# A change to a kernel

A Trainium2 kernel in raw Bass. Each change is traced through the code before it is run; then its result is given, and at the end why.

## The inputs

From the reference program:

~~~python
D_MODEL = 1024
BATCH = 1
SEQ = 1024
DEPTH = 1
DEC_BATCH = 8
DEC_SEQ = 1
PAST_LEN = 2048
PAGE_SIZE = 128
N_HEADS_NSA = 8
HEAD_DIM = 64
N_KV_HEADS = 2
GQA_GROUP = N_HEADS_NSA // N_KV_HEADS
CMP_BLOCK = 32
CMP_STRIDE = 16
CMP_HIDDEN = 256
SEL_BLOCK = 64
SEL_TOPK = 16
WINDOW = 512
N_BRANCH = 3
HG_HEADS = 4
HG_DK = 128
HG_DV = 128
HG_CHUNK = 32
NSA_WIDTH = N_HEADS_NSA * HEAD_DIM
HG_WIDTH = HG_HEADS * HG_DK
HG_VWIDTH = HG_HEADS * HG_DV
MIX_WIDTH = NSA_WIDTH + HG_VWIDTH
KV_WIDTH = 2 * N_KV_HEADS * HEAD_DIM
IN_SPLITS = (NSA_WIDTH, KV_WIDTH, KV_WIDTH, KV_WIDTH, N_BRANCH * N_HEADS_NSA,
             HG_WIDTH, HG_WIDTH, HG_VWIDTH, HG_VWIDTH)
IN_WIDTH = sum(IN_SPLITS)
D_FF = -(-8 * D_MODEL // (3 * 256)) * 256
D_PLE = 256
SEL_QBLOCK = 64
WIN_QBLOCK = 128
SCALE = HEAD_DIM ** -0.5
NEG_INF = -1e30
FORCED_SCORE = 1e9
EPS = 1e-6
kernel_name = "nsa_hgrn2_parallel_heads_decode_step"
~~~

The reference program's inputs, by name, type and shape:

~~~text
x_prompt: float32 [1, 1024, 1024]
x_sample: float32 [8, 1, 1024]
cache_kv_cmp: float32 [1, 160, 128, 2, 2, 64]
cache_kv_slc: float32 [1, 160, 128, 2, 2, 64]
state_kv_win: float32 [1, 8, 512, 2, 2, 64]
state_hgrn: float32 [1, 8, 4, 128, 128]
page_table: int32 [8, 16]
p_prompt: float32 [1, 1, 1024, 256]
p_sample: float32 [1, 8, 1, 256]
norm_mix: float32 [1, 1024]
w_in: float32 [1, 1024, 3352]
cmp_pos: float32 [1, 2, 32, 64]
cmp_w1: float32 [1, 2, 2048, 256]
cmp_w2: float32 [1, 2, 256, 64]
hg_lb: float32 [2, 512]
norm_nsa_out: float32 [1, 512]
norm_hg_out: float32 [1, 512]
w_out: float32 [1, 1024, 1024]
norm_ffn: float32 [1, 1024]
w_gate_up: float32 [1, 1024, 5632]
w_down: float32 [1, 2816, 1024]
norm_ple: float32 [1, 1024]
w_ple_gate: float32 [1, 1024, 1024]
w_ple_proj: float32 [1, 256, 1024]
norm_final: float32 [1024]
~~~

## The kernel

This version passes the check below. Parts that the changes do not touch are left out, as marked.

~~~python
from contextlib import ExitStack
import concourse.bass as bass
import concourse.mybir as mybir
from concourse.alu_op_type import AluOpType as ALU
import numpy as np
ACT = mybir.ActivationFunctionType
F32 = mybir.dt.float32
I32 = mybir.dt.int32
F32R = mybir.dt.float32r
AX = mybir.AxisListType
P = 128
SEQ, DEC = 1024, 8
T = SEQ + DEC
GROUPS = 3
# ... lines 15 to 32 left out
V_MIX, V_NSA, V_HG, V_FFN, V_PLE, V_FINAL, V_LB, V_EPS = 0, 8, 12, 16, 24, 32, 40, 48
V_HEAD0, V_HEAD1, V_COLS = 49, 50, 51
class Chain:
    def __init__(self, engine, semaphore, count=0):
        self.engine, self.semaphore, self.count = engine, semaphore, count
    def __call__(self, instruction):
        instruction.then_inc(self.semaphore, 1)
        self.count = self.count + 1
# ... lines 41 to 65 left out
def load_and_split(nc, m):
    with ExitStack() as stack:
# ... lines 68 to 95 left out
        def _(act):
# ... lines 97 to 104 left out
            following.make_high(act)
        @block.vector
        def _(dve):
            nc.vector.memset(m.total[:], 0.0).then_inc(added[0], 1)
            for c in range(KC):
# ... lines 110 to 114 left out
                if c % 2 == 0:
                    dve.wait_ge(squared, c + 1)
                    dve.wait_ge(added[0], c // 2 + 1)
                    nc.vector.tensor_tensor(m.total[:], m.total[:], squares[:, 0], ALU.add).then_inc(added[0], 1)
# ... lines 119 to 121 left out
            nc.vector.tensor_tensor(m.total[:], m.total[:], odd_total[:], ALU.add)
# ... lines 123 to 129 left out
class NormFactor:
    def __init__(self, nc, m, sem, name, banks):
        self.nc, self.m, self.banks = nc, m, banks
        self.mean_ready = sem(f"{name}_mean_ready")
        self.root_ready = sem(f"{name}_root_ready")
        self.ready = sem(f"{name}_factor_ready")
    def mean(self, pe):
        for g in range(GROUPS):
            self.nc.tensor.matmul(self.banks[g][:, 0:G], self.m.mean_weights[:], self.m.total[:, cols(g)],
                                  start=True, stop=True).then_inc(self.mean_ready, 1)
    def root(self, act):
        for g in range(GROUPS):
            act.wait_ge(self.mean_ready, g + 1)
            self.nc.scalar.activation(self.m.scale[:, cols(g)], self.banks[g][:, 0:G], ACT.Sqrt,
                                      bias=self.m.vectors[:, V_EPS:V_EPS + 1]).then_inc(self.root_ready, 1)
    def invert(self, dve):
        for g in range(GROUPS):
            dve.wait_ge(self.root_ready, g + 1)
# ... lines 148 to 150 left out
def final_norm(nc, m):
    with ExitStack() as stack:
        sem = phase(nc, stack)
        result = stack.enter_context(nc.sbuf_tensor("result", [P, KC, T], F32))
        factor = NormFactor(nc, m, sem, "final", m.bank[0:3])
# ... lines 156 to 158 left out
        def _(pe):
            factor.mean(pe)
        @block.scalar
        def _(act):
            factor.root(act)
        @block.vector
        def _(dve):
            factor.invert(dve)
# ... lines 167 to 184 left out
class FirstWeights:
# ... lines 186 to 195 left out
    def make_high(self, act):
        n = self.weights.counts[0]
        act.wait_ge(self.arrived[0], 16)
        self.nc.scalar.activation(self.buffers.high[:, 0, 0:n], self.buffers.raw[:, 0, 0:n],
                                  ACT.Copy).then_inc(self.high_ready, 1)
    def make_low(self, dve):
        n = self.weights.counts[0]
        dve.wait_ge(self.high_ready, 1)
        self.nc.vector.tensor_tensor(self.buffers.low[:, 0, 0:n], self.buffers.raw[:, 0, 0:n],
                                     self.buffers.high[:, 0, 0:n].bitcast(F32), ALU.subtract)
class SplitWeights:
    def __init__(self, nc, sem, name, buffers, weights, primed=False, following=None):
        self.nc, self.weights, self.primed, self.following = nc, weights, primed, following
        self.raw, self.high, self.low = buffers.raw, buffers.high, buffers.low
        self.arrived = [sem(f"{name}_arrived{s}") for s in range(2)]
        self.high_ready = [sem(f"{name}_high_ready{s}") for s in range(2)]
        self.ready = [sem(f"{name}_split_ready{s}") for s in range(2)]
        self.done = [sem(f"{name}_product_done{s}") for s in range(2)]
    def load_all(self, sp, turns):
        def load(weights, turn, s):
            sp.dma_start(self.raw[:, s, 0:weights.counts[s]], weights.source(turn, s)).then_inc(self.arrived[s], 16)
        for s in range(2):
            if self.primed:
                sp.sem_inc(self.arrived[s], 16)
            else:
                load(self.weights, 0, s)
        with sp.Fori(1, turns) as i:
            for s in range(2):
                sp.wait_ge(self.ready[s], i)
                load(self.weights, i, s)
        if self.following:
            for s in range(2):
                sp.wait_ge(self.ready[s], turns)
                load(self.following, 0, s)
            sp.wait_ge(self.arrived[1], 16 * (turns + 1))
    def make_high(self, act, turn, s, first=False, last=False):
        if first and self.primed and s == 0:
            act.sem_inc(self.high_ready[s], 1)
            return
        if last and (s == 1 or not self.following):
            return
        n = (self.following if last else self.weights).counts[s]
        act.wait_ge(self.arrived[s], turn * 16 + 16)
        if not first:
            act.wait_ge(self.done[s], turn * GROUPS)
        self.nc.scalar.activation(self.high[:, s, 0:n], self.raw[:, s, 0:n], ACT.Copy).then_inc(self.high_ready[s], 1)
    def make_low(self, dve, turn, s, first=False, last=False):
        if first and self.primed and s == 0:
            dve.sem_inc(self.ready[s], 1)
            return
        if last and (s == 1 or not self.following):
            return
        n = (self.following if last else self.weights).counts[s]
        dve.wait_ge(self.high_ready[s], turn + 1)
        self.nc.vector.tensor_tensor(self.low[:, s, 0:n], self.raw[:, s, 0:n], self.high[:, s, 0:n].bitcast(F32),
                                     ALU.subtract).then_inc(self.ready[s], 1)
    def product(self, out, s, source, g):
        high, low = source
        n = self.weights.counts[s]
        for k in range(n):
            self.nc.tensor.matmul(out, self.high[:, s, k], high[:, k, cols(g)], start=k == 0, stop=False)
            self.nc.tensor.matmul(out, self.high[:, s, k], low[:, k, cols(g)], start=False, stop=False)
            last = self.nc.tensor.matmul(out, self.low[:, s, k], high[:, k, cols(g)], start=False, stop=k == n - 1)
        return last.then_inc(self.done[s], 1)
def turns_but_last(engine, turns, work):
    with engine.Fori(0, turns - 1) as i:
        work(i, False)
    work(turns - 1, True)
def feature_weights(m, first):
    return Weights(lambda i, s: m.dram["w_feature"][i * 2 + (first + s)], (KC, KC))
def project_features(nc, m, name, first, targets, norm=False, decode=False):
    with ExitStack() as stack:
        sem = phase(nc, stack)
        w = SplitWeights(nc, sem, name, m.buffers, feature_weights(m, first), primed=True)
        banks_free = [sem(f"{name}_banks_free{s}") for s in range(2)]
        factor = NormFactor(nc, m, sem, name, (m.bank[6], m.bank[7], m.bank[5]))
        tokens_mean, tokens_root = sem(f"{name}_tokens_mean"), sem(f"{name}_tokens_root")
        tokens_ready = sem(f"{name}_tokens_ready")
        finished = sem(f"{name}_finished")
        recurrence = DecodeRecurrence(nc, m, stack, sem) if decode else None
        block = stack.enter_context(nc.Block())
        turns = 2 * len(targets)
        @block.sync
        def _(sp):
            w.load_all(sp, turns)
        @block.tensor
# ... lines 282 to 298 stand in the diff
                        if decode and g == 0:
                            recurrence.spread(pe, i * 2 + s, s)
                    if decode:
                        recurrence.read(pe, i * 2 + s, s)
            if decode:
# ... lines 304 to 318 stand in the diff
            for c in range(4 * len(targets)):
                target, function = targets[c // 4]
                i, s = c // 2, c % 2
                if i + 1 < turns:
                    w.make_high(act, i + 1, s)
                if function is not None:
                    for g in range(GROUPS):
                        act.wait_ge(banks_free[s], (i + 1) * GROUPS + g + 1)
                        nc.scalar.activation(target[:, c % 4, cols(g)], target[:, c % 4, cols(g)],
                                             function).then_inc(finished, 1)
                if decode:
                    recurrence.store(act, c)
                    if 1 <= c < DEC - 1:
                        recurrence.load(act, c + 1)
            if decode:
                recurrence.finish(act)
        @block.vector
        def _(dve):
            for s in range(2):
                dve.sem_inc(banks_free[s], GROUPS)
                w.make_low(dve, 0, s, first=True)
            if norm:
                factor.invert(dve)
                dve.wait_ge(tokens_root, 1)
                nc.vector.reciprocal(m.token_scale[:, 0:8], m.token_scale[:, 0:8])
                nc.vector.reciprocal(m.token_scale[0:DEC, 8:9], m.token_scale[0:DEC, 8:9]).then_inc(tokens_ready, 1)
            if decode:
                recurrence.prepare(dve)
            for c in range(4 * len(targets)):
                target, i, s = targets[c // 4][0], c // 2, c % 2
                if decode:
                    recurrence.stage(dve, c)
                for g in range(GROUPS):
                    dve.wait_ge(w.done[s], i * GROUPS + g + 1)
                    nc.vector.tensor_tensor(target[:, c % 4, cols(g)], m.bank[3 * s + g][:, 0:G], m.scale[:, cols(g)],
                                            ALU.mult).then_inc(banks_free[s], 1)
                    if decode and g == 0:
                        recurrence.update(dve, c)
                if i + 1 < turns:
                    w.make_low(dve, i + 1, s)
def lower_bound(nc, m):
    with ExitStack() as stack:
        sem = phase(nc, stack)
        step_done = sem("lower_step")
        exp_ready = sem("lower_exp")
        block = stack.enter_context(nc.Block())
        a0, a1 = m.vectors[:, V_LB:V_LB + 4], m.vectors[:, V_LB + 4:V_LB + 8]
        lb, rest, top, shifted = m.lower[:, 0:4], m.lower[:, 4:8], m.lower[:, 8:12], m.lower[:, 12:20]
        @block.vector
        def _(dve):
            step = Chain(dve, step_done)
            step(nc.vector.tensor_tensor(top, a0, a1, ALU.max))
            step(nc.vector.tensor_tensor(shifted[:, 0:4], a0, top, ALU.subtract))
            step(nc.vector.tensor_tensor(shifted[:, 4:8], a1, top, ALU.subtract))
            dve.wait_ge(exp_ready, 1)
            step(nc.vector.tensor_tensor(top, shifted[:, 0:4], shifted[:, 4:8], ALU.add))
            step(nc.vector.reciprocal(top, top))
            step(nc.vector.tensor_tensor(lb, shifted[:, 0:4], top, ALU.mult))
            step(nc.vector.tensor_scalar(rest, lb, -1.0, 1.0, ALU.mult, ALU.add))
        @block.scalar
        def _(act):
            act.wait_ge(step_done, 3)
            nc.scalar.activation(shifted, shifted, ACT.Exp).then_inc(exp_ready, 1)
def project_tokens(nc, m, name, groups, keys=(), stores=None):
    with ExitStack() as stack:
        sem = phase(nc, stack)
        raw = stack.enter_context(nc.sbuf_tensor(f"{name}_raw", [P, 2, 512], F32))
        high = stack.enter_context(nc.sbuf_tensor(f"{name}_high", [P, KC, 512], F32R))
        low = stack.enter_context(nc.sbuf_tensor(f"{name}_low", [P, KC, 512], F32R))
        arrived = [sem(f"{name}_arrived{s}") for s in range(2)]
        high_ready = sem(f"{name}_high_ready")
        low_ready = sem(f"{name}_low_ready")
        tile_done = sem(f"{name}_tile_done")
        tile_kept = sem(f"{name}_tile_kept")
        turned = sem(f"{name}_turned")
        keys_kept = sem(f"{name}_keys_kept")
        block = stack.enter_context(nc.Block())
        @block.sync
        def _(sp):
            n = 0
# ... lines 399 to 441 left out
        def _(dve):
# ... lines 443 to 448 left out
            for group, (target, start, width) in enumerate(groups):
                for k in range(KC):
                    make_low(group, k, width)
                for i, (first, count) in enumerate(TILES):
                    dve.wait_ge(tile_done, n + 1)
                    nc.vector.tensor_scalar(target[0:count, i, 0:width], m.bank[n % 6][0:count, 0:width],
                                            m.token_scale[0:count, i:i + 1], None, ALU.mult).then_inc(tile_kept, 1)
# ... lines 456 to 487 left out
def hgrn_prompt(nc, m):
    with ExitStack() as stack:
# ... lines 490 to 535 left out
        def _(act):
# ... lines 537 to 562 left out
            following.make_high(act)
# ... lines 564 to 772 left out
def compress(nc, m, prompt):
    with ExitStack() as stack:
# ... lines 775 to 778 left out
        count = 1 if prompt else DEC
# ... lines 780 to 789 left out
        before = sb("hidden_before", [P, 2, KVH, n_half])
# ... lines 791 to 898 left out
        def _(act):
            act.sem_inc(blocks_kept, 2)
            act.wait_ge(zeroed, 3 if prompt else 1)
            def work(n, slot):
                for u in range(UNITS):
# ... lines 904 to 910 left out
                    nc.scalar.activation(hidden[:, u // 2, u % 2], before[:, u % 2], ACT.Silu,
                                         bias=m.hidden_bias[:, u:u + 1]).then_inc(hidden_ready, 1)
# ... lines 913 to 948 left out
def prompt_attention(nc, m, part, cache):
    with ExitStack() as stack:
# ... lines 951 to 966 left out
        top, bias, total = sb("score_max", [P, 2, 2]), sb("exp_bias", [P, 2, 2]), sb("exp_total", [P, 4, 2])
# ... lines 968 to 1061 left out
        def _(act):
            def copy(to, source):
                return nc.scalar.activation(to, source, ACT.Copy)
            with act.Fori(0, TURNS) as j:
                for n in range(N + 1):
                    if n < N:
# ... lines 1068 to 1071 left out
                        if is_near(n):
                            nc.scalar.activation(probs[:, n % 2, w:w + P], m.pair[n % 2][:, w:w + P], ACT.Exp,
                                                 scale=SCALE, bias=bias[:, n % 2, 1:2],
                                                 accum_out=total[:, n % 4, 1:2])
                        nc.scalar.activation(probs[:, n % 2, 0:w], m.pair[n % 2][:, 0:w], ACT.Exp, scale=SCALE,
                                             bias=bias[:, n % 2, 0:1],
                                             accum_out=total[:, n % 4, 0:1]).then_inc(probs_ready, 1)
# ... lines 1079 to 1099 left out
        def _(dve):
# ... lines 1101 to 1105 left out
            def maximum(j, n):
# ... lines 1107 to 1124 left out
                nc.vector.tensor_scalar(bias[:, n % 2, 0:c], top[:, n % 2, 0:c], -SCALE, None,
# ... lines 1126 to 1131 left out
            def combine(j, n, seen):
# ... lines 1133 to 1136 left out
                nc.vector.reciprocal(coefficient[:, n % 4, 0:c], total[:, n % 4, 0:c]).then_inc(inverse_ready, 1)
# ... lines 1138 to 1183 left out
def decode_scores(nc, m):
    with ExitStack() as stack:
# ... lines 1186 to 1188 left out
        R = ROWS
# ... lines 1190 to 1274 left out
        def _(act):
            act.wait_ge(small_in, 48)
            nc.scalar.activation(gate[:], gate[:], ACT.Sigmoid).then_inc(exp_done, 1)
            for n, scores in enumerate((cmp[:, 0:N_CMP_D], win[:], slc[:])):
                act.wait_ge(bias_ready, n + 1)
                nc.scalar.activation(scores, scores, ACT.Exp, scale=SCALE, bias=small[:, 3 + n:4 + n],
# ... lines 1281 to 1354 left out
def decode_values(nc, m):
    with ExitStack() as stack:
# ... lines 1357 to 1405 left out
        def _(act):
# ... lines 1407 to 1412 left out
            nc.scalar.activation(m.row_sums[:, 0:QT], m.row_sums[:, 0:QT], ACT.Sqrt, scale=1.0 / NSA,
                                 bias=m.vectors[:, V_EPS:V_EPS + 1]).then_inc(rooted, 1)
# ... lines 1415 to 1430 left out
def norm_recurrent(nc, m):
    with ExitStack() as stack:
# ... lines 1433 to 1459 left out
        def _(act):
# ... lines 1461 to 1470 left out
            nc.scalar.activation(sums[:], sums[:], ACT.Sqrt, scale=1.0 / P,
                                 bias=m.vectors[:, V_EPS:V_EPS + 1]).then_inc(rooted, 1)
# ... lines 1473 to 1527 left out
def mix_features(nc, m):
    with ExitStack() as stack:
# ... lines 1530 to 1543 left out
        def _(act):
            nc.scalar.activation(squares[:], m.o_nsa[0:DEC, QT], ACT.Square, accum_out=sums).then_inc(summed, 1)
            act.wait_ge(summed, 1)
            nc.scalar.activation(sums, sums, ACT.Sqrt, scale=1.0 / NSA,
                                 bias=m.vectors[0:DEC, V_EPS:V_EPS + 1]).then_inc(rooted, 1)
# ... lines 1549 to 1594 left out
class NextNorm:
# ... lines 1596 to 1600 left out
    def clear(self, dve):
        self.nc.vector.memset(self.m.total[:], 0.0).then_inc(self.added, 1)
# ... lines 1603 to 1611 left out
    def on_vector(self, dve, c, g):
# ... lines 1613 to 1621 left out
        total = self.m.total[:, cols(g)]
        self.nc.vector.tensor_tensor(total, total, self.squares[:, g], ALU.add).then_inc(self.added, 1)
def add_linear(nc, m, name, weights, source, primed=False, following=None, load=False, norm=None):
    with ExitStack() as stack:
# ... lines 1626 to 1628 left out
        if norm:
            squares = stack.enter_context(nc.sbuf_tensor(f"{name}_squares", [P, GROUPS, G], F32))
            following_norm = NextNorm(nc, m, squares, sem, name, *norm)
# ... lines 1632 to 1647 left out
        def _(act):
            if load:
                act.dma_start(m.h[:], m.dram["x"]).then_inc(residual_in, 16)
            for s in range(2):
                w.make_high(act, 0, s, first=True)
            def work(i, last):
                for s in range(2):
                    w.make_high(act, i + 1, s, last=last)
# ... lines 1656 to 1680 left out
def gated_pair(nc, m, name, weights, sources, turns, function, finish, primed=False, following=None, norm_second=True,
               first_part=True, embedding=False, final=False):
    with ExitStack() as stack:
# ... lines 1684 to 1687 left out
        factor = NormFactor(nc, m, sem, name, (m.bank[6], m.bank[7], m.bank[5]))
# ... lines 1689 to 1705 left out
        def _(pe):
            if first_part:
                factor.mean(pe)
            with pe.Fori(0, turns) as i:
                for s in range(2):
                    pe.wait_ge(w.ready[s], i + 1)
                    if s and first_part:
                        pe.wait_ge(factor.root_ready, GROUPS)
# ... lines 1714 to 1719 left out
        def _(act):
            for s in range(2):
                w.make_high(act, 0, s, first=True)
            if first_part:
                factor.root(act)
# ... lines 1725 to 1727 left out
            def work(i, last):
                w.make_high(act, i + 1, 0, last=last)
# ... lines 1730 to 1736 left out
                w.make_high(act, i + 1, 1, last=last)
# ... lines 1738 to 1743 left out
        def _(dve):
# ... lines 1745 to 1747 left out
            if first_part:
                factor.invert(dve)
# ... lines 1750 to 1792 left out
    first, _ = PARTS[part]
    return Weights(lambda i, s: m.dram["w_gate_up"][i + first, :, s * KC:(s + 1) * KC], (KC, KC))
def down_weights(m, part):
    first, count = PARTS[part]
# ... lines 1797 to 1800 left out
def feed_forward(nc, m):
    def place(tensor):
        return lambda i, g: tensor[:, bass.ds(i, 1), cols(g)].rearrange("p a t -> p (a t)")
    for n, (first, count) in enumerate(PARTS):
        down = down_weights(m, n)
        last = n + 1 == len(PARTS)
# ... lines 1807 to 1809 left out
        add_linear(nc, m, f"down{n}", down, m.xn, primed=True, following=following,
                   norm=(V_PLE, m.normed) if last else None)
# ... lines 1812 to 1816 left out
def layer(nc, d):
    m = Tensors(d)
    with ExitStack() as stack:
# ... lines 1820 to 1822 left out
        m.bank = [psum[:, i * 512:(i + 1) * 512] for i in range(8)]
# ... lines 1824 to 1837 left out
        m.total, m.scale = sb("square_total", [P, T]), sb("token_factor", [P, T])
        with ExitStack() as dense:
            m.normed = tuple(dense.enter_context(nc.sbuf_tensor(f"normed_{part}", [P, KC, T], F32R))
# ... lines 1841 to 1843 left out
            add_linear(nc, m, "out", out_weights(m), m.xn, following=gate_up_weights(m, 0), load=True,
                       norm=(V_FFN, m.normed))
# ... lines 1846 to 1852 left out
def mixers(nc, m, d, start):
    with ExitStack() as stack:
# ... lines 1855 to 1861 left out
        m.total, m.scale = over("x_square_total", [P, T]), over("x_token_factor", [P, T])
        m.token_scale = over("x_token_factor_rows", [P, 9])
# ... lines 1864 to 1866 left out
        with ExitStack() as recurrent:
            m.q_b = recurrent.enter_context(nc.sbuf_tensor("q_b", [P, 4, T], F32))
            m.forget = recurrent.enter_context(nc.sbuf_tensor("forget", [P, 4, T], F32))
            project_features(nc, m, "recurrent", 0, ((m.q_b, ACT.Silu), (m.forget, ACT.Sigmoid)), norm=True)
# ... lines 1871 to 2024 left out
~~~

## The check

Each version is built for the chip and then run in the instruction-level simulator with its race detector on. The run must end, and the outputs must be finite and agree with the reference within bounds. A version can fail by a data race, a semaphore race, a deadlock, NaN or inf, wrong values, a read of memory that it has not written, or a refusal by the build. The simulator fills memory that was never written with NaN and refuses most reads of bytes that still belong to an earlier tile. The race detector takes semaphore waits and drains, with what follows from them, as order. Queue order serves between TensorE's matmuls and transposes, except in the row-tile case below; on another engine it does not order a compute instruction's write after an earlier compute instruction's read, whatever the distance. It also counts as data races, when nothing orders them, two engines on one PSUM bank and 32-partition quadrant, reads included; two matmuls from different row tiles of one tiling mode into one bank and quadrant; and two Pool instructions in which different Q7 cores both read or both write the same 16 partitions, the cores being counted from each operand's start partition. A wait on an engine's compute instruction covers its earlier compute instructions. Most reads of SBUF or PSUM bytes last written under another tensor's name are refused, padding included.

## Change 1, to the kernel above

~~~diff
--- before.py
+++ after.py
@@ -282,17 +282,18 @@
         def _(pe):
             if norm:
                 factor.mean(pe)
-                pe.wait_ge(factor.root_ready, 1)
                 for i, (start, count) in enumerate(TILES):
-                    last = nc.tensor.matmul(m.bank[6][0:count, i:i + 1], m.total[:, start:start + count],
+                    last = nc.tensor.matmul(m.bank[4][0:count, i:i + 1], m.total[:, start:start + count],
                                             m.mean_weights[:, 0:1], start=True, stop=True)
                 last.then_inc(tokens_mean, 1)
-                pe.wait_ge(factor.root_ready, GROUPS)
             if decode:
                 recurrence.add_nothing(pe, first=True)
             with pe.Fori(0, turns) as i:
                 for s in range(2):
                     pe.wait_ge(w.ready[s], i + 1)
+                    if s and norm:
+                        pe.wait_ge(factor.root_ready, GROUPS)
+                        pe.wait_ge(tokens_root, 1)
                     for g in range(GROUPS):
                         pe.wait_ge(banks_free[s], i * GROUPS + (g + 1))
                         w.product(m.bank[3 * s + g][:, 0:G], s, m.xn, g)
@@ -304,15 +305,15 @@
                 recurrence.add_nothing(pe, first=False)
         @block.scalar
         def _(act):
+            for s in range(2):
+                w.make_high(act, 0, s, first=True)
             if norm:
                 factor.root(act)
                 act.wait_ge(tokens_mean, 1)
                 eps = m.vectors[:, V_EPS:V_EPS + 1]
-                nc.scalar.activation(m.token_scale[:, 0:8], m.bank[6][:, 0:8], ACT.Sqrt, bias=eps)
-                nc.scalar.activation(m.token_scale[0:DEC, 8:9], m.bank[6][0:DEC, 8:9], ACT.Sqrt,
+                nc.scalar.activation(m.token_scale[:, 0:8], m.bank[4][:, 0:8], ACT.Sqrt, bias=eps)
+                nc.scalar.activation(m.token_scale[0:DEC, 8:9], m.bank[4][0:DEC, 8:9], ACT.Sqrt,
                                      bias=eps[0:DEC]).then_inc(tokens_root, 1)
-            for s in range(2):
-                w.make_high(act, 0, s, first=True)
             if decode:
                 for b in range(2):
                     recurrence.load(act, b)
~~~

### Trace

1. The diff by hunk.
 - PE: the wait `root_ready >= 1` before the token matmuls goes. The nine [count,1] token outputs move from `m.bank[6]` to `m.bank[4]`. The wait `root_ready >= GROUPS` moves from before the loop to the `s == 1` half, joined by a wait on `tokens_root >= 1`.
 - ACT: the two `make_high(act, 0, s, first=True)` calls move ahead of `factor.root`, and the two token Sqrt reads move to bank 4.

2. Removed `root_ready >= 1`. `NormFactor` receives `(m.bank[6], m.bank[7], m.bank[5])`, so the means for g=0,1,2 sit in banks 6, 7, 5. The old token matmuls rewrote bank 6 and had to follow ACT's first read. Does anything else now need that order? The new outputs go to bank 4, which holds none of the three means. While ACT reads 6, 7 or 5, PE writes 4: different banks, no collision.

3. Bank 4, write then read. Nine matmuls with `start=True` write columns 0..8. The Trainium skill's PSUM page says such a flag clears the bank's bits but not its data, so the earlier columns survive. Columns 0..7 have 128 rows and column 8 has 8. `last.then_inc(tokens_mean, 1)` follows the ninth, and matmuls complete in program order. ACT waits for 1, then reads `[:, 0:8]` and `[0:DEC, 8:9]`: precisely what was written.

4. Bank 4, reuse. Products use `m.bank[3 * s + g]`: s=0 takes 0,1,2; s=1 takes 3,4,5. Bank 4 is s=1, g=1. Can PE write it while ACT still reads token means? For i=0, s=1, PE waits `tokens_root >= 1`; that increment is on the second Sqrt, and a wait on it covers the first. The write is ordered after both.

5. Bank 5 holds the g=2 mean and is s=1, g=2. `root_ready >= GROUPS` stands before the s=1 products. `root` increments once per g, so 3 means all three reads finished. Banks 0..2, now written sooner at s=0, hold neither means nor token sums, and DVE reads them only after `w.done[0]`. That early start meets no reader.

6. Cycle test, turn 0.
 - SP: primed, so `arrived[0]` and `arrived[1]` become 16 without any wait.
 - ACT: s=0 raises `high_ready[0]` to 1; s=1 waits `arrived[1] >= 16`, met, and rounds into `high[:,1]`. Then root waits `mean_ready` 1,2,3.
 - PE: the three means and nine token matmuls are issued with no printed wait before them.
 - DVE: `banks_free[s]` gets 3 each, `ready[0]` = 1; `make_low` s=1 waits `high_ready[1] >= 1`, met before root; then `invert`.
 - PE s=0 needs `ready[0] >= 1` and `banks_free[0] >= 1,2,3`, all met. PE s=1 needs `ready[1] >= 1`, `root_ready >= 3` and `tokens_root >= 1`, none of which needs a product.
 No cycle appears.

7. Later turns. `targets` has two entries, so turns = 4. At i=1, s=0 PE waits `banks_free[0] >= 4,5,6`, supplied by DVE's multiplies for c=0. ACT at c=0 waits `arrived[0] >= 32` and `done[0] >= 3`, from the first s=0 products. At i=3, s=1 the `root_ready` and `tokens_root` waits are constant thresholds already met. Neither semaphore is cleared in the printed lines, and each has only ACT's increments, so no rival increment can meet them.

8. Moved `make_high`. It reads `raw[:,1]` and writes `high[:,1]`. Could the earlier write overtake a reader? The first product reading `high[:,1]` waits `ready[1]`, raised after `make_low`, itself after `high_ready[1]`. The old prefix of ACT waits involved only PE means, which gave no order with the DMA that filled `raw[:,1]`, so no DMA order is lost. The preceding phase's own completion wait is in left-out lines.

9. Scale use. DVE multiplies read `m.scale` after `factor.invert`; its last lines are left out but untouched. The removed PE wait concerned root, not DVE's reciprocal, so no ordering of the reciprocal came through it. `m.total` is only read here, by PE. With products now overlapping root, PE reads weights and `m.xn` while ACT writes `m.scale` and `m.token_scale`; the `over` placements are left out, but scale must live beside both through this phase.

10. Calls with `norm=False`: both PE additions are skipped, and ACT's order is the same. In the printed norm call, decode is off, so no recurrence work joins the new overlap.

11. Weighing. No fault was found. The riskiest access is the s=1, g=1 product write into bank 4 after ACT's token reads, closed by `pe.wait_ge(tokens_root, 1)`. The residual doubt lies in hidden overlays. The forecast is a pass.

Verdict before the run: it passes the check (chance of passing: 93 in 100).

### Result

The version passed the check.

## Why change 1 passed

A near version failed with a data race:

~~~text
RaceCondition: Single-core race (core 0)
READ(features_raw_49) without proper synchronization with prior op WRITE(features_raw_49) that updates recurrent_arrived1 to 32, but this READ only waited on recurrent_arrived1 >= 16. The prior op is SDMA packets on HWDGE queue of SP (qSPDynamicHW) engines 0,1,2,3,4,5,6,7,8,9,10,11,12,13,14,15 (#16 on engine 0).
[cut]
~~~

From that version to this one:

~~~diff
--- before.py
+++ after.py
@@ -315,6 +315,4 @@
                 nc.scalar.activation(m.token_scale[0:DEC, 8:9], m.bank[4][0:DEC, 8:9], ACT.Sqrt,
                                      bias=eps[0:DEC]).then_inc(tokens_root, 1)
-            for s in range(2):
-                w.make_high(act, 0, s, first=True)
             if decode:
                 for b in range(2):
~~~

The easy place to break is slot 1 of `raw`, which is refilled early. In this version ACT rounds it once in turn 0: `make_high` waits `arrived[1]` >= 16, reads `raw[:,1]` and raises `high_ready[1]` to 1. DVE's `make_low` waits for that and raises `ready[1]` to 1. Only then does SP pass `sp.wait_ge(self.ready[s], i)` with i = 1 and load turn 1, which brings `arrived[1]` to 32. The refill therefore follows both reads.

The near version kept the second `make_high` loop after `factor.root`. The first call had already let SP start the refill, while the second call read `raw[:,1]` again after waiting for only 16. This is the message's pair: a write that brings `recurrent_arrived1` to 32 against a read that waited for 16. The second loop's slot-0 call only increments, since the phase is primed. The deciding rule comes from the code and message: a read must be ordered with the refill of its slot.

The new overlap is ordered too: token sums use bank 4, and `pe.wait_ge(tokens_root, 1)` with `pe.wait_ge(factor.root_ready, GROUPS)` holds back the slot-1 products in banks 3, 4 and 5.

On a chip. No chip run of this version is shown, and a pass in the simulator leaves that open.

The trace in hindsight. The forecast was right. Steps 4 and 5 decided the PSUM side: token sums in bank 4 and the third mean in bank 5 are read before slot-1 products write there. Step 6 followed the turn-0 handshake correctly. Step 8 examined readers of `high[:,1]` and the load before, but did not follow SP's refill of `raw[:,1]` after `ready[1]` reaches 1, the hazard that the near version hit; single use makes it safe. Steps 8 and 9 left doubts on left-out lines, the preceding phase's completion and the `over` placements; the pass settles both for the simulator.

To carry over. When a rounding or copy step is moved ahead of other work in a refilled buffer's handshake, check that the old call is gone and that every read of the slot precedes the increment that releases its refill.
